# A change to a kernel

A Trainium2 kernel in raw Bass. Each change is traced through the code before it is run; then its result is given, and at the end why.

## The inputs

From the reference program:

~~~python
D_MODEL = 1024
BATCH = 1
SEQ = 256
DEPTH = 2
HEAD_DIM = 64
ROPE_DIM = HEAD_DIM // 4
ROPE_THETA = 500000.0
NORM_EPS = 1e-6
Q_BLOCK = 128
SCALE = HEAD_DIM ** -0.5
NEG = -1e30
FORCE = 1e9
NSA_HEADS = 5
CMP_BLOCK = 32
CMP_STRIDE = 16
CMP_HIDDEN = 128
SLC_BLOCK = 64
SLC_TOPN = 16
WIN = 512
DSA_HEADS = 5
IDX_HEADS = 8
IDX_DIM = 32
IDX_ROPE_DIM = IDX_DIM // 4
DSA_TOPK_MAX = 256
DIL_PAIRS = ((128, 1), (512, 4), (2048, 16))
DIL_HEADS_PER_GROUP = 2
DIL_HEADS = len(DIL_PAIRS) * DIL_HEADS_PER_GROUP
DIL_KEYS = DIL_PAIRS[0][0] // DIL_PAIRS[0][1] + 1
D_MIX = (NSA_HEADS + DSA_HEADS + DIL_HEADS) * HEAD_DIM
D_FF = 2816
CONV_WIDTH = 3
IN_SPLITS = (
    NSA_HEADS * HEAD_DIM,
    HEAD_DIM, HEAD_DIM,
    HEAD_DIM, HEAD_DIM,
    HEAD_DIM, HEAD_DIM,
    3 * NSA_HEADS,
    DSA_HEADS * HEAD_DIM, HEAD_DIM, HEAD_DIM,
    IDX_HEADS * IDX_DIM, IDX_DIM, IDX_HEADS,
    DIL_HEADS * HEAD_DIM, DIL_HEADS * HEAD_DIM, DIL_HEADS * HEAD_DIM,
)
DEPTH_2 = 1
def setup_inputs(seed=0):
    out = dict(first_inputs(seed))
    for name, value in second_inputs(seed + 1).items():
        if name != "x":
            out[name + "_2"] = value
    return out
def setup_inputs(seed=0):
    import zlib
    import numpy as np
    out = dict(_drawn_inputs(seed))
    spreads = {}
    factors = {'cmp_pos': 4.847,
     'conv_b': 3.905,
     'lru_b_a_2': 64.0,
     'lru_b_x_2': 52.181,
     'hgrn_norm_2': 3.982,
     'lru_conv_b_2': 4.097}
    for name, (base, spread) in spreads.items():
        noise = np.random.default_rng([zlib.crc32(name.encode()), seed]).standard_normal(out[name].shape)
        drawn = base * np.exp(spread * noise) if base else spread * noise
        out[name] = jnp.asarray(drawn.astype(out[name].dtype))
    for name, factor in factors.items():
        out[name] = (out[name] * factor).astype(out[name].dtype)
    return out
~~~

## The kernel

This version passes the check below. Parts that the changes do not touch are left out, as marked.

~~~python
from contextlib import ExitStack
from itertools import zip_longest
import numpy as np
import concourse.bass as bass
from concourse import mybir
F32 = mybir.dt.float32
F32R = mybir.dt.float32r
BF16 = mybir.dt.bfloat16
ALU = mybir.AluOpType
ACT = mybir.ActivationFunctionType
AX = mybir.AxisListType
D = 1024
# ... lines 13 to 15 left out
NEG = -1e30
# ... lines 17 to 22 left out
BRANCHES = (3, 1, 0, 2)
# ... lines 24 to 51 left out
def stream_plan():
    plan = []
# ... lines 54 to 68 left out
        for half in range(2):
# ... lines 70 to 84 left out
        self.owner.prev = (self.sem, self.n)
# ... lines 86 to 95 left out
        self.e, self.counting, self.seen, self.prev = e, counting, {}, None
    def wait_ge(self, sem, value):
        if self.seen.get(sem.name, 0) < value:
            self.e.wait_ge(sem, value)
            self.seen[sem.name] = value
# ... lines 101 to 105 left out
def program(nc, wst, prm, msk, prm2, gains, lvl, x, out):
    ctx = ExitStack()
    with ctx:
# ... lines 109 to 112 left out
        plan = stream_plan()
        tile_at = {entry[1:5]: m for m, entry in enumerate(plan)}
# ... lines 115 to 122 left out
        hb2 = sb("hb2", [128, 8, 2, L], F32R)
# ... lines 124 to 130 left out
        rl = sb("rl", [128, 2, 512])
# ... lines 132 to 143 left out
        PB = [ctx.enter_context(nc.psum_tensor(f"pb{i}", [128, 512], F32)) for i in range(8)]
# ... lines 145 to 170 left out
        half = take(8)
# ... lines 172 to 179 left out
        gs = take(32)[:, 0:30].rearrange("p (t g) -> p t g", t=2)
        m8 = take(8)
        hx, h2, h3 = take(32), take(32), take(32)
        h5 = take(80)
        kcm = take(32)
        ce = take(160)
        cev = ce.rearrange("p (t h n) -> p t h n", t=2, h=5)
        cm, cd = take(10), take(10)
        cmv = cm.rearrange("p (t h) -> p t h", t=2)
        cdv = cd.rearrange("p (t h) -> p t h", t=2)
        den, nm, co = take(42), take(42), take(42)
        f6, w6, z4 = take(6), take(6), take(4)
        g0 = gs.rearrange("p t (h b) -> p t h b", b=3)
# ... lines 193 to 213 left out
        spread_r = rl[:, 1, 0:L]
# ... lines 215 to 227 left out
        def signals(owner, names):
            return [Signal(owner, sem(n)) for n in names.split()]
        (warm_mm, half_used, used, turned, mm_qk, mm_idx, mm_cmp, mm_kv, mm_cs, mm_score, mm_pt, mm_val, mm_last, mm_ce,
         mm_small, mm_level, spread) = pe_all = signals(
# ... lines 232 to 244 stand in the diff
        s_xh = [sem("s_x0"), sem("s_x1")]
        s_prm, s_msk, s_out, s_prm2, s_lvl, s_gb = (sem(n) for n in ("s_prm", "s_msk", "s_out", "s_prm2", "s_lvl", "s_gb"))
        def is_raw(m):
            return plan[m][0] == "raw"
        order = [m for m in range(NT) if not is_raw(m)]
        nth = {m: n for n, m in enumerate(order)}
        def landed(m):
            return s_raw[m % RAW], 16 * (m // RAW + 1)
        def on_pool(m):
            _, l, name, j, _, _ = plan[m]
            if l < 2:
# ... lines 256 to 262 stand in the diff
            return nth[m] % SPL
        def slot_before(m):
            return order[nth[m] - SPL] if nth[m] >= SPL else None
# ... lines 266 to 278 left out
        def full(slot, c, scale=1.0):
            return (c, 128, scale, [(slot, 0, 0, 128)])
# ... lines 281 to 299 left out
        SL, WI, DI, DS, NS = "slc", "win", "dil", "dsa", "nsa"
# ... lines 301 to 305 left out
        jobs = {2 * p + i: job for p, pair in enumerate(pairs) for i, job in enumerate(pair)}
        LAST = len(pairs) - 1
        THIRD = 8
        def halves_of(p):
            return [2 * p + i for i in range(len(pairs[p]))]
        def end_of(p):
            return 2 * p + len(pairs[p]) - 1
        def segment(k, h, t):
            if k in (SL, WI):
                return 21 * t + 2 * place[NS][h] + (k == WI), R + h // 2, 64 * (h % 2), C_VW if k == WI else C_VS
# ... lines 316 to 318 left out
        def feature(k, h):
            return {NS: h, DS: 5 + (h - 1) % 5, DI: 10 + h}[k]
        def weights_at(j):
            i = 2 * (j // 2 % 3) + j % 2
            return E[:, i, :] if i < 4 else XN[:, 0, 512 * (i - 4):512 * (i - 4) + 512]
        def turned_at(j):
# ... lines 325 to 330 stand in the diff
        def columns(j):
            return [segment(q, h, jobs[j][1])[0] for q, h in segments(j)]
        OUTB = {(0, 0): 4, (1, 0): 5, (0, 1): 0, (1, 1): 1}
# ... lines 334 to 347 left out
        def last_down(l, t, n):
            m = tile_at[l, "down", LAST_DOWN[l], 0]
            return used[m] if t and n else half_used[m, t, n]
# ... lines 351 to 364 left out
        def tensor_program(e):
# ... lines 366 to 522 left out
                def transposed(first, last):
                    for n in range(first, last + 1):
                        b = PAIRB[n]
                        bank_free(b)
                        for i, (c, w, _, _) in enumerate(turn_pairs[n]):
                            for t in range(2):
                                mm = e.transpose(PB[b][0:w, i * L + t * 128:i * L + t * 128 + 128], P[:, t, c:c + w], ident)
                        mm.then_inc(*mm_qk(l, n))
                        free[b] = qk(l, n)
# ... lines 532 to 603 left out
            def attention(l, transposed, evicted):
# ... lines 605 to 610 left out
                def mask_of(j):
                    k, t, hs = jobs[j]
# ... lines 613 to 618 left out
                def score_products(j):
                    k, t, hs = jobs[j]
# ... lines 621 to 630 left out
                def scores(p):
                    js = halves_of(p)
                    q.wait_ge(s_msk, 16)
                    for j in js:
                        k, t, hs = jobs[j]
                        n, ns = 128 * (t + 1), len(segments(j))
                        kept = [SW] if k == NS else [KB] if k == DS else [KD + h // 2 for h in hs]
# ... lines 638 to 650 left out
                                    mm.then_inc(*mm_score(l, j))
                    for j in js:
                        free[j % 2] = exped[l, j]
# ... lines 654 to 660 stand in the diff
                        mm.then_inc(*mm_pt(l, j))
                        free[b] = pt_done(j)[l, j]
                def value_products(j):
                    k, t, hs = jobs[j]
                    segs = segments(j)
                    for h in hs:
# ... lines 667 to 669 left out
                        ops = [(P[:, kt, segment(s, g, t)[3]:segment(s, g, t)[3] + 64],
                                turned_at(j)[:, 128 * (i * (t + 1) + kt):128 * (i * (t + 1) + kt) + 128])
                               for i, (s, g) in enumerate(segs) if g == h for kt in range(t + 1)]
                        if k == NS:
                            ops.append((vbd[:, h, :], QT[0:80, CT, 128 * t:128 * t + 128]))
                        for i, (vv, pp) in enumerate(ops):
                            yield o, vv, pp, i == 0, i == len(ops) - 1
                def values(p, *banks):
                    js = halves_of(p)
# ... lines 679 to 689 left out
                def hidden_turned():
                    q.wait_ge(*cmp_v[l, "hidden"])
# ... lines 692 to 695 left out
                def keys_and_values():
                    q.wait_ge(*cmp_v[l, "gelu"])
# ... lines 698 to 702 left out
                def compressed_scores():
                    q.wait_ge(*cmp_v[l, "vbd"])
# ... lines 705 to 720 left out
                def last_values():
                    m = tile_at[l, "in", 5, 0]
                    wh, wl = (w[:, 0:512].rearrange("p (k c) -> p k c", k=8) for w in parts(m))
                    weights_ready(m)
                    bank_free(7)
                    o = PB[7][0:64, 0:256]
                    for k in range(8):
                        q.wait_ge(*n1[k])
                        e.matmul(o, wh[:, k, :], hh[:, k, :], start=k == 0, stop=False)
                        e.matmul(o, wh[:, k, :], hl[:, k, :], start=False, stop=False)
                        mm = e.matmul(o, wl[:, k, :], hh[:, k, :], start=False, stop=k == 7)
                    mm.then_inc(*used(m))
                def last_values_turned():
                    q.wait_ge(*last_v[l])
                    for t in range(2):
                        mm = e.transpose(PB[7][:, 256 + 64 * t:320 + 64 * t], rl[0:64, 0, 128 * t:128 * t + 128],
                                         ident[0:64, 0:64])
                    mm.then_inc(*mm_last(l))
                    free[7] = dve[l, "last values"]
# ... lines 740 to 750 left out
                turned(0)
# ... lines 752 to 754 left out
                turned(1)
# ... lines 756 to 763 left out
                turned(2)
                part(3, 1, 0)
                values(1)
                values(2)
                turned(3)
                scores(4)
# ... lines 770 to 776 stand in the diff
                q.wait_ge(*roped_g[l, "qc"])
                transposed(11, 12)
# ... lines 779 to 789 stand in the diff
                out_half(0, 0, 1)
                turned(7)
                out_half(1, 0, 0)
                turned(8)
                q.wait_ge(*dve[l, "last values"])
                values(7, 7)
                turned(9)
# ... lines 797 to 799 left out
                free[4], free[5], free[6], free[7] = (mix_hl[l, b] for b in range(4))
# ... lines 801 to 808 left out
            def second_block():
# ... lines 810 to 812 left out
                tok = [tile_at[2, "tok", 0, k] for k in range(2)]
# ... lines 814 to 830 left out
                def products(i):
                    left = ks if i == 7 else W[i % 2]
                    q.wait_ge(*level_w[i])
# ... lines 834 to 908 left out
                def branch(n, half):
                    m = tile_at[2, "branch", BRANCHES[n], half]
# ... lines 911 to 973 left out
        def scalar_program(e):
# ... lines 975 to 983 left out
            def ahead(*tile):
                split(two_on(*tile))
            def square_half(n, h):
                ss = norm_of[n][:, 0:4]
                for t in range(2):
                    q.wait_ge(*stream_ready(n, t, h))
                    e.activation(squared(n, t, h), X[:, t, 512 * h:512 * h + 512], ACT.Square,
                                 scale=1.0 / 32, accum_out=ss[:, 2 * t + h:2 * t + h + 1]).then_inc(*squares(n, t, h))
            def high_half(n, h, gain):
                q.wait_ge(s_prm, 16)
                for b in (2 * h, 2 * h + 1):
                    q.wait_ge(*turned[n, b])
                    for i in range(2):
                        k = 2 * b + i
                        a = e.activation(hh[:, k, :], PB[TURNB[n[0]][h][b % 2]][:, i * L:i * L + L], ACT.Copy,
                                         scale=gain[:, k:k + 1])
                    a.then_inc(*hh_done(n, b))
            def diagonal(n):
                for t in range(2):
                    q.wait_ge(*powed[n, t])
                    e.activation(PT[:, 0, 128 * t:128 * t + 128], ident, ACT.Copy,
                                 scale=norm_of[n][:, 6 + t:7 + t]).then_inc(*diag(n, t))
            def layer(l):
                def project(b, t, bank):
# ... lines 1008 to 1010 left out
                    e.activation(P[:, t, c0:c0 + w], PB[bank][:, 0:w], ACT.Copy,
                                 scale=norm_of["n1", l][:, 6 + t:7 + t]).then_inc(*proj0(l, b, t))
                def transposed(n):
                    b = PAIRB[n]
                    q.wait_ge(*mm_qk[l, n])
                    for i, (c, w, scale, copies) in enumerate(turn_pairs[n]):
                        for slot, r0, r1, rows in copies:
                            a = e.activation(QT[r1:r1 + rows, slot, :], PB[b][r0:r0 + rows, i * L:i * L + L], ACT.Copy,
                                             scale=scale)
                    a.then_inc(*qk_a(l, n))
                def indexer(t):
                    n = 128 * (t + 1)
                    q.wait_ge(*mm_idx[l, t])
                    for h in range(4):
# ... lines 1025 to 1028 left out
                        e.activation(rl[:, h % 2, 0:2 * n], PB[4 + h][:, 0:2 * n], ACT.Relu,
                                     scale=0.0625).then_inc(*relu(l, t, h))
# ... lines 1031 to 1071 left out
                if l == 0:
                    e.activation(lam6[0], par("lam"), ACT.Abs).then_inc(*act())
                    q.wait_ge(*q.prev)
                    e.activation(lam6[1], lam6[0], ACT.Exp, scale=-1.0).then_inc(*act("lam"))
                for j in range(11):
                    ahead(l, "up", j, 0)
                    for i in range(2):
                        q.wait_ge(*(used if i else half_used)[tile_at[l, "up", j, 0]])
                        if j:
                            q.wait_ge(*ff_conv[l, j - 1])
                        e.activation(ua[:, i, :], PB[i][:, L:2 * L], ACT.Copy).then_inc(*ff_low(l, j, i))
                    ahead(l, "up", 11 + j, 0)
                    if j:
                        q.wait_ge(*gl_done[tile_at[l, "down", j - 1, 0]])
                    q.wait_ge(*ff_sum[l, j, "scaled"])
                    for i in range(2):
                        f = 2 * j + i
                        e.activation(cc[:, i, :], ua[:, i, :], ACT.Identity, scale=cw[:, 3 * f + 2:3 * f + 3],
                                     bias=cbp[:, f:f + 1]).then_inc(*ff_cc(l, j, i))
                    if j:
                        q.wait_ge(*ff_glu[l, j - 1])
                    for i in range(2):
                        q.wait_ge(*(used if i else half_used)[tile_at[l, "up", 11 + j, 0]])
                        e.activation(uu[:, i, :], PB[2 + i][:, L:2 * L], ACT.Copy).then_inc(*ff_low(l, j, 2 + i))
                    if 0 < j < 10:
                        ahead(l, "down", j - 1, 0)
                    q.wait_ge(*ff_conv[l, j])
                    e.activation(th[:, :, :], cc[:, :, :], ACT.Tanh, scale=0.5).then_inc(*ff_tanh(l, j))
                    q.wait_ge(*ff_glu[l, j])
                    if j >= 2:
                        q.wait_ge(*used[tile_at[l, "down", j - 2, 0]])
# ... lines 1103 to 1110 stand in the diff
                        if p >= 3:
                            q.wait_ge(*mm_pt[l, end_of(p - 3)])
                        if k == DI and t == 0:
                            c = segment(k, hs[0], t)[0]
                            e.activation(weights_at(j)[:, 0:3 * n], PB[b][:, 0:3 * n], ACT.Exp, bias=nm[:, c:c + 1],
                                         accum_out=den[:, c:c + 1]).then_inc(*exped(l, j))
                            continue
                        for i, s in enumerate(columns(j)):
# ... lines 1119 to 1124 stand in the diff
                        if pt_done(j) is pt_v:
                            continue
                        q.wait_ge(*mm_pt[l, j])
                        if p >= 2:
                            q.wait_ge(*mm_val[l, p - 2])
                        e.activation(turned_at(j)[:, 0:n], PB[2 + j % 2][:, 0:n], ACT.Copy).then_inc(*pt_a(l, j))
                def shares():
                    for i in range(2):
                        s = segment(DI, i, 1)[0]
                        q.wait_ge(*dve[l, i, "least"])
                        e.activation(f6[:, 3 * i:3 * i + 3], nm[:, s:s + 3], ACT.Exp, scale=-1.0,
                                     bias=z4[:, i:i + 1]).then_inc(*act(l, i, "share"))
                def mixed(b):
                    q.wait_ge(*mm_val[l, 5 if b < 2 else LAST])
                    e.activation(hh[:, 2 * b:2 * b + 2, :], PB[4 + b][:, :].rearrange("p (k q) -> p k q", k=2),
                                 ACT.Copy).then_inc(*mix_hh(l, b))
                ahead(l, "in", 2, 0)
                q.wait_ge(*cmp_v[l, "gelu in"])
# ... lines 1143 to 1180 stand in the diff
                weights(9)
                turned(7)
                turned(8)
                ahead(l, "out", 1, 0)
                turned(9)
                mixed(2)
                mixed(3)
            def post_square(n, t, c, done):
                q.wait_ge(*done(t, c))
                e.activation(E[:, 2 * t + c, :], PB[DOWNB[t, c]][:, :], ACT.Square, scale=1.0 / 32,
                             accum_out=norm_of[n][:, 2 * t + c:2 * t + c + 1]).then_inc(*squares(n, t, c))
            def keep_y(n, src):
                if n >= 2:
                    q.wait_ge(*used[tile_at[2, "branch", BRANCHES[n - 2], 1]])
                e.activation(gh[:, n % 2, :, :], src, ACT.Copy).then_inc(*gh_done("y", n))
            def second_block():
# ... lines 1197 to 1205 left out
                for b in range(4):
                    q.wait_ge(*dve["scaled", b])
                    q.wait_ge(*used[tile_at[2, "tok", 0, b // 2]])
                    e.activation(hh[:, 2 * b:2 * b + 2, :], scaled[:, 2 * b:2 * b + 2, :], ACT.Copy).then_inc(*hh_done("in", b))
                ahead(2, "in", 4, 0)
                for t in range(2):
                    q.wait_ge(*used[tile_at[2, "tok", 0, 1]])
                    e.activation(vt[:, t, :], PB[4 + t][:, 0:256], ACT.Copy, scale=norm_of[n][:, 6 + t:7 + t])
                    q.wait_ge(*dve["half scales"])
                    e.activation(g1[:, t, :], PB[4 + t][:, 256:512], ACT.Tanh,
                                 scale=norm_of[n][:, t:t + 1]).then_inc(*act("tokens", t))
                def scan_branch():
                    ab, l1 = dd
                    q.wait_ge(*used[tile_at[2, "in", 4, 0]])
                    e.activation(ab, halves(6), ACT.Abs).then_inc(*act())
                    q.wait_ge(*q.prev)
                    e.activation(l1, ab, ACT.Exp, scale=-1.0).then_inc(*act())
# ... lines 1223 to 1262 left out
                for f in range(2):
                    a = e.activation(xc[:, f, :], PB[0][:, 256 * f:256 * f + 256], ACT.Identity,
                                     scale=lcw[:, 4 * f + 3:4 * f + 4], bias=lcb[:, f:f + 1])
                a.then_inc(*act("xc"))
                ahead(2, "in", 1, 0)
                q.wait_ge(*used[tile_at[2, "in", 1, 0]])
                e.activation(cc[:, :, :], halves(1), ACT.Copy)
                e.activation(th[:, :, :], halves(1), ACT.Square).then_inc(*act("gelu in"))
                ahead(2, "in", 2, 0)
                q.wait_ge(*dve["gelu in"])
                e.activation(th[:, :, :], th[:, :, :], ACT.Tanh, scale=float(np.sqrt(2.0 / np.pi))).then_inc(*act("gelu"))
                q.wait_ge(*used[tile_at[2, "in", 2, 0]])
                e.activation(xp, halves(2), ACT.Copy).then_inc(*act("pool in"))
# ... lines 1276 to 1284 left out
                e.activation(aa, T_r, ACT.Exp).then_inc(*act("a"))
# ... lines 1286 to 1288 left out
                q.wait_ge(*used[tile_at[2, "in", 8, 0]])
                e.activation(pr, halves(0), ACT.Copy).then_inc(*act("conv in"))
# ... lines 1291 to 1293 left out
                for f in range(2):
                    a = e.activation(cv[:, f, :], pr[:, f, :], ACT.Copy, scale=scw[:, 3 * f + 2:3 * f + 3])
                a.then_inc(*act("conv"))
                q.wait_ge(*dve["lru square"])
                e.activation(xc, xc, ACT.Sqrt, scale=-1.0).then_inc(*act("lru root"))
# ... lines 1299 to 1301 left out
                def merged_high(half):
                    for b in (2 * half, 2 * half + 1):
                        q.wait_ge(*mm_small["merged", b])
                        e.activation(merged_at(b)[0], halves(MERGEB[half][b % 2]), ACT.Copy,
                                     scale=0.5).then_inc(*hh_done("merged", b))
                going = True
                for n, k in enumerate(BRANCHES):
# ... lines 1309 to 1314 stand in the diff
                                q.wait_ge(*mm_small["pool"])
                                q.wait_ge(*dve["pool diff"])
                                for f in range(2):
                                    a = e.activation(s4[:, f, :], PB[6][:, 256 * f:256 * f + 256], ACT.Copy,
                                                     scale=psc[:, f:f + 1])
# ... lines 1320 to 1322 left out
                            if n == 3 and qq == 3:
                                merged_high(0)
                            for t in range(2) if qq % 2 else ():
                                q.wait_ge(*(used if t else half_used)[tile_at[2, "gate", k, qq]])
                                if n >= 2:
                                    q.wait_ge(*(b_used[0, qq // 2, t] if n == 2 else b_used[1, qq // 2, t, "sum"]))
# ... lines 1329 to 1335 stand in the diff
                ahead(2, "out", 0, 0)
                merged_high(1)
                ahead(2, "out", 1, 0)
                ahead(2, "out", 0, 1)
                summed_by = lambda t, n: (used if t else half_used)[tile_at[2, "out", n, 1]]
# ... lines 1341 to 1350 left out
                for j in range(16):
                    ahead(2, "up", j, 0)
                    z = (cc, th)[j % 2][:, :, :]
                    q.wait_ge(*ff_glu[2, j])
                    if j >= 2:
                        q.wait_ge(*used[tile_at[2, "down", j - 2, 0]])
                    e.activation(gh[:, j % 2, :, :], z, ACT.Copy).then_inc(*gh_done(tile_at[2, "down", j, 0]))
# ... lines 1358 to 1366 left out
        def vector_program(e):
            q = VQ
            def split(m):
# ... lines 1370 to 1373 left out
                if slot_before(m) is not None:
                    q.wait_ge(*used[slot_before(m)])
                e.tensor_tensor(wlo[:, split_slot(m), 0:w], raw[:, m % RAW, 0:w], whi[:, split_slot(m), 0:w].bitcast(F32),
                                ALU.subtract).then_inc(*lo_v(m))
            def ahead(*tile):
                split(two_on(*tile))
# ... lines 1380 to 1443 left out
            def layer(l):
# ... lines 1445 to 1450 left out
                def transposed(n):
                    b = PAIRB[n]
                    q.wait_ge(*mm_qk[l, n])
                    for i, (c, w, scale, copies) in enumerate(turn_pairs[n]):
                        for slot, r0, r1, rows in copies:
                            v = e.tensor_scalar(QT[r1:r1 + rows, slot, :], PB[b][r0:r0 + rows, i * L:i * L + L], scale, None,
                                                ALU.mult)
                    v.then_inc(*qk_v(l, n))
# ... lines 1459 to 1476 left out
                def selection(t, first, last):
                    n = 128 * (t + 1)
                    q.wait_ge(*dve[l, t, "indexed"])
                    for _ in range(first, last):
                        q.wait_ge(*q.prev)
                        e.max(m8, sc[:, t, 0:n]).then_inc(*dve())
                        q.wait_ge(*q.prev)
                        e.match_replace(sc[:, t, 0:n], m8, sc[:, t, 0:n], -3e38).then_inc(*dve(l, t, "chosen"))
# ... lines 1485 to 1530 left out
                rope(e, q, rt, dve, roped(l, "ik"), C_IQ, 9, 32, 4, "cosi", "sini")
                q.wait_ge(*roped[l, "ik"])
# ... lines 1533 to 1541 stand in the diff
                    s = QT[64 * c:64 * c + 64, KCV, :]
                    q.wait_ge(*dve[l, "E zero"])
                    q.wait_ge(*qk_v[l, 2])
# ... lines 1545 to 1548 left out
                for c in range(2):
                    o = PT[:, c, 0:256].rearrange("p (j n) -> p j n", j=16)
                    for hf in range(2):
                        sap = E[:, c, 16 * hf:16 * hf + 256].rearrange("p (n j i) -> p i j n", n=16, j=8, i=2)[:, 0, :, :]
                        pos = par(f"pos{l}")[:, 16 * c + 8 * hf:16 * c + 8 * hf + 8].unsqueeze(2).broadcast_to([128, 8, 16])
# ... lines 1554 to 1565 left out
                transposed(6)
                transposed(8)
                q.wait_ge(*mm_cmp[tile_at[l, "c", 1, 0]])
# ... lines 1569 to 1584 stand in the diff
                                    h3[:, 16:32].unsqueeze(1).broadcast_to([128, 5, 16]), 0.5, None, ALU.mult)
                    e.tensor_scalar(h2[:, 0:16], h3[:, 0:16], 0.5, None, ALU.mult).then_inc(*cmp_v(l, "gelu"))
                    e.memset(kcm, 0.0).then_inc(*dve(l, "kcm"))
                def compressed():
# ... lines 1589 to 1593 left out
                    e.tensor_tensor(vbd[:, :, :], PB[4][0:80, 384:448].unsqueeze(1).broadcast_to([80, 5, 64]),
                                    par("blk")[0:80, :].rearrange("p (h d) -> p h d", h=5), ALU.mult).then_inc(*cmp_v(l, "vbd"))
                def compressed_scores():
                    q.wait_ge(*mm_cs[l])
                    e.tensor_tensor(cev, PB[5][:, 0:192].rearrange("p (t h n) -> p t h n", t=2, h=6)[:, :, 0:5, :],
                                    par("cmask").rearrange("p (t n) -> p t n", t=2).unsqueeze(2).broadcast_to([128, 2, 5, 16]),
                                    ALU.add).then_inc(*cmp_v(l, "scores"))
# ... lines 1601 to 1639 stand in the diff
                divided(3)
                selection(0, 3, 8)
                select()
# ... lines 1643 to 1664 stand in the diff
                divided(9)
                turned(8)
                turned(9)
                mixed(2)
                mixed(3)
# ... lines 1670 to 1680 left out
                for j in range(11):
# ... lines 1682 to 1689 left out
                    e.tensor_tensor(ua, ua, spread_r.unsqueeze(1).broadcast_to([128, 2, L]),
                                    ALU.mult).then_inc(*ff_sum(l, j, "scaled"))
                    ahead(l, "up", 11 + j, 0)
                    for i in range(2):
                        f = 2 * j + i
                        ap, c = ua[:, i, :], cc[:, i, :]
                        q.wait_ge(*ff_cc[l, j, i])
# ... lines 1697 to 1699 left out
                        e.scalar_tensor_tensor(c[:, 2:L], ap[:, 0:L - 2], cw[:, 3 * f:3 * f + 1], c[:, 2:L], ALU.mult,
                                               ALU.add).then_inc(*(ff_conv(l, j) if i else dve()))
                    if 0 < j < 10:
                        ahead(l, "down", j - 1, 0)
                    q.wait_ge(*ff_tanh[l, j])
# ... lines 1705 to 1708 left out
                    e.scalar_tensor_tensor(th[:, :, :], th[:, :, :], 0.5, uu, ALU.mult, ALU.mult).then_inc(*ff_glu(l, j))
                    m = tile_at[l, "down", j, 0]
                    q.wait_ge(*gh_done[m])
                    e.tensor_tensor(gl[:, j % 2, :, :], th[:, :, :], gh[:, j % 2, :, :].bitcast(F32),
                                    ALU.subtract).then_inc(*gl_done(m))
# ... lines 1714 to 1720 left out
            def attention(l):
                def highest(p):
                    for j in halves_of(p):
                        k, t, hs = jobs[j]
                        b, n, ns = j % 2, 128 * (t + 1), len(segments(j))
                        q.wait_ge(*mm_score[l, j])
                        if k == DI and t == 0:
                            c = columns(j)[0]
                            e.tensor_reduce(nm[:, c:c + 1], PB[b][:, 0:3 * n], AX.X, ALU.max, negate=True).then_inc(*maxed(l, j))
                            continue
                        at_ = columns(j)
                        e.tensor_reduce(nm[:, at_[0]:at_[-1] + 1], PB[b][:, 0:ns * n].rearrange("p (h n) -> p h n", n=n),
                                        AX.X, ALU.max, negate=True).then_inc(*maxed(l, j))
                def divided(p):
                    for j in halves_of(p):
                        k, t, hs = jobs[j]
                        n = 128 * (t + 1)
# ... lines 1738 to 1752 stand in the diff
                            v = e.tensor_scalar(o, o, co[:, s:s + 1], None, ALU.mult)
                        v.then_inc(*normed(l, j))
                def shares():
# ... lines 1756 to 1759 left out
                    for i in range(2):
# ... lines 1761 to 1764 left out
                        e.tensor_tensor(w6[:, 3 * i:3 * i + 3], f, den[:, s:s + 3], ALU.mult).then_inc(*dve())
# ... lines 1766 to 1768 left out
                        e.reciprocal(z, z).then_inc(*dve())
                        q.wait_ge(*q.prev)
                        for j, c, g in ((2 * THIRD - 2 + i, 0, 0), (2 * THIRD - 2 + i, 1, 1), (2 * THIRD + i, 0, 2)):
                            w = weights_at(j)[:, 256 * c:256 * c + 256]
                            v = e.tensor_scalar(w, w, f[:, g:g + 1], z, ALU.mult, ALU.mult)
                            if g:
                                v.then_inc(*normed(l, j))
                def mixed(b):
                    q.wait_ge(*mix_hh[l, b])
                    o = slice(2 * b, 2 * b + 2)
                    e.tensor_tensor(hl[:, o, :], PB[4 + b][:, :].rearrange("p (k q) -> p k q", k=2),
                                    hh[:, o, :].bitcast(F32), ALU.subtract).then_inc(*mix_hl(l, b))
                def turned(p):
                    for j in halves_of(p):
                        n = len(segments(j)) * (jobs[j][1] + 1) * 128
                        if pt_done(j) is pt_v:
                            q.wait_ge(*mm_pt[l, j])
                            q.wait_ge(*mm_val[l, p - 2])
                            e.tensor_copy(turned_at(j)[:, 0:n], PB[2 + j % 2][:, 0:n]).then_inc(*pt_v(l, j))
                return highest, divided, shares, turned, mixed
            def post_gain(n, t, c, gain_at):
# ... lines 1790 to 1792 left out
                e.tensor_tensor(XN[:, t, cs], PB[DOWNB[t, c]][:, :], gb[:, cs], ALU.mult).then_inc(*b_used(n, t, c))
            def post_add(n, t):
                z = norm_of[n]
                q.wait_ge(*powed[n, t])
                q.wait_ge(*b_used[n, t, 1])
# ... lines 1798 to 1804 left out
            def second_block():
# ... lines 1806 to 1987 left out
                e.scalar_tensor_tensor(th[:, :, :], th[:, :, :], 1.0, cc[:, :, :], ALU.add, ALU.mult).then_inc(*dve("gelu"))
# ... lines 1989 to 2025 left out
                q.wait_ge(*used[tile_at[2, "in", 9, 0]])
# ... lines 2027 to 2044 left out
                def merged_low(half):
                    for b in (2 * half, 2 * half + 1):
                        high, low = merged_at(b)
                        q.wait_ge(*hh_done["merged", b])
                        e.scalar_tensor_tensor(low, halves(MERGEB[half][b % 2]), 0.5, high.bitcast(F32), ALU.mult,
                                               ALU.subtract).then_inc(*b_used("merged", b))
                going = True
                for n, k in enumerate(BRANCHES):
                    for half in range(2):
                        for qq in gates_of(n == 0, half):
                            ahead(2, "gate", k, qq)
                            if going:
                                going = next(deep, "end") != "end"
                            if n == 0 and qq == 0:
                                q.wait_ge(*act["pool out"])
                                keep_y(1, s4)
# ... lines 2061 to 2067 stand in the diff
                            keep_y(2, th[:, :, :])
                        for t in range(2):
                            c = slice(512 * half, 512 * half + 512)
                            q.wait_ge(*(used if t else half_used)[m])
                            q.wait_ge(*gated[n, half, t])
                            gt, ms = GT[:, n % 2, t, c], MT[:, t, c]
                            e.scalar_tensor_tensor(gt if n else ms, gt, 1.0, PB[branch_bank(n, half, t)][:, :], ALU.add,
                                                   ALU.mult).then_inc(*b_used(n, half, t))
# ... lines 2076 to 2081 stand in the diff
                ahead(2, "out", 0, 1)
                q.wait_ge(*dve["final"])
                post_gain("post1", 0, 0, 32)
# ... lines 2085 to 2101 left out
                for j in range(16):
# ... lines 2103 to 2108 left out
                    e.scalar_tensor_tensor(z, z, 0.0, z, ALU.max, ALU.mult).then_inc(*ff_glu(2, j))
                    q.wait_ge(*gh_done[m])
                    e.tensor_tensor(gl[:, j % 2, :, :], z, gh[:, j % 2, :, :].bitcast(F32), ALU.subtract).then_inc(*gl_done(m))
# ... lines 2112 to 2258 left out
def lay_weights(inputs, plan):
# ... lines 2260 to 2265 left out
    mixed = np.r_[0:320, 384:640, 320:384, 640:1024]
# ... lines 2267 to 2295 left out
def lay_params(inputs):
# ... lines 2297 to 2317 left out
    cm = np.where((ends[None, :] <= q[:, None]) & (np.arange(16) < 15)[None, :], 0.0, NEG)
# ... lines 2319 to 2382 left out
~~~

## The check

Each version is built for the chip and then run in the instruction-level simulator with its race detector on. The run must end, and the outputs must be finite and agree with the reference within bounds. A version can fail by a data race, a semaphore race, a deadlock, NaN or inf, wrong values, a read of memory that it has not written, or a refusal by the build. The simulator fills memory that was never written with NaN and refuses most reads of bytes that still belong to an earlier tile.

## Change 1, to the kernel above

~~~diff
--- before.py
+++ after.py
@@ -232,13 +232,13 @@
             TQ, "warm_mm half_used used turned mm_qk mm_idx mm_cmp mm_kv mm_cs mm_score mm_pt mm_val mm_last mm_ce "
                 "mm_small mm_level spread")
         (hi, squares, diag, hh_done, proj0, qk_a, gate_exp, relu, tanh_h, exped, pt_a, last_v, ce_turned, mix_hh, act,
-         ff_low, ff_cc, ff_tanh, gh_done, gated) = act_all = signals(
+         ff_low, ff_cc, ff_tanh, gh_done, gated, normed_a) = act_all = signals(
             SQ, "hi squares diag hh_done proj0 qk_a gate_exp relu tanh_h exped pt_a last_v ce_turned mix_hh act "
-                "ff_low ff_cc ff_tanh gh_done gated")
+                "ff_low ff_cc ff_tanh gh_done gated normed_a")
         (lo_v, x_new, mean_sq, hl_done, proj1, roped, qk_v, zeroed, pos_done, scored, cmp_v, maxed, normed, selected,
-         mix_hl, pt_v, dve, ff_sum, ff_conv, ff_glu, gl_done, level_w, picked, b_used) = dve_all = signals(
+         mix_hl, pt_v, dve, ff_sum, ff_conv, ff_glu, gl_done, level_w, picked, b_used, divisor) = dve_all = signals(
             VQ, "lo_v x_new mean_sq hl_done proj1 roped qk_v zeroed pos_done scored cmp_v maxed normed selected "
-                "mix_hl pt_v dve ff_sum ff_conv ff_glu gl_done level_w picked b_used")
+                "mix_hl pt_v dve ff_sum ff_conv ff_glu gl_done level_w picked b_used divisor")
         lo_g, powed, zero_g, roped_g, ones_set, pool = pool_all = signals(GQ, "lo_g powed zero_g roped_g ones_set pool")
         every = [*pe_all, *act_all, *dve_all, *pool_all]
         s_raw = [sem(f"s_raw{i}") for i in range(RAW)]
@@ -256,7 +256,7 @@
                 return name == "out" or name == "in" and j in (2, 3, 5)
             if name == "gate":
                 return BRANCHES.index(j) < 2 or plan[m][4] % 2 == 0
-            return name == "branch" or name == "out" and plan[m][4] == 0 or name == "tok" and plan[m][4] == 1
+            return name == "branch" or name == "out" and j == 0 or name == "tok" and plan[m][4] == 1
         def lo_of(m):
             return lo_g if on_pool(m) else lo_v
         def split_slot(m):
@@ -325,6 +325,8 @@
             return XN[:, 1, 512 * (j % 2):512 * (j % 2) + 512] if j // 2 % 2 else PT[:, j % 2, :]
         def pt_done(j):
             return pt_v if j > 8 and j % 2 else pt_a
+        def norm_done(j):
+            return normed_a if jobs[j][0] == NS and (j % 2 or len(jobs[j][2]) == 1 and jobs[j][1] == 0) else normed
         def segments(j):
             k, t, hs = jobs[j]
             return [(q, h) for h in hs for q in ((SL, WI) if k == NS else (k,))]
@@ -654,7 +656,7 @@
                 def turned(p):
                     for j in halves_of(p):
                         b, n = 2 + j % 2, len(segments(j)) * (jobs[j][1] + 1) * 128
-                        q.wait_ge(*normed[l, j])
+                        q.wait_ge(*norm_done(j)[l, j])
                         bank_free(b)
                         for c in range(0, n, 128):
                             mm = e.transpose(PB[b][:, c:c + 128], weights_at(j)[:, c:c + 128], ident)
@@ -770,7 +772,6 @@
                 part(3, 1, 1)
                 values(3)
                 scores(5)
-                last_values()
                 turned(4)
                 scores(6)
                 evicted(3)
@@ -779,11 +780,12 @@
                 values(4, 6)
                 turned(5)
                 scores(7)
-                last_values_turned()
+                last_values()
                 values(5)
                 turned(6)
                 free[4], free[5] = mix_hl[l, 0], mix_hl[l, 1]
                 scores(8)
+                last_values_turned()
                 out_half(0, 0, 0)
                 values(6)
                 scores(9)
@@ -1103,8 +1105,8 @@
                     e.activation(gh[:, j % 2, :, :], th[:, :, :], ACT.Copy).then_inc(*gh_done(tile_at[l, "down", j, 0]))
                 ahead(l, "down", 9, 0)
             def attention(l, transposed, project):
-                def weights(p):
-                    for j in halves_of(p):
+                def weights(p, i=None):
+                    for j in halves_of(p) if i is None else halves_of(p)[i:i + 1]:
                         k, t, hs = jobs[j]
                         b, n = j % 2, 128 * (t + 1)
                         q.wait_ge(*maxed[l, j])
@@ -1119,6 +1121,16 @@
                             a = e.activation(weights_at(j)[:, i * n:i * n + n], PB[b][:, i * n:i * n + n], ACT.Exp,
                                              bias=nm[:, s:s + 1], accum_out=den[:, s:s + 1])
                         a.then_inc(*exped(l, j))
+                def divided(p):
+                    for j in halves_of(p):
+                        if norm_done(j) is normed:
+                            continue
+                        n = 128 * (jobs[j][1] + 1)
+                        q.wait_ge(*divisor[l, j])
+                        for i, s in enumerate(columns(j)):
+                            o = weights_at(j)[:, i * n:i * n + n]
+                            a = e.activation(o, o, ACT.Copy, scale=co[:, s:s + 1])
+                        a.then_inc(*normed_a(l, j))
                 def turned(p):
                     for j in halves_of(p):
                         n = len(segments(j)) * (jobs[j][1] + 1) * 128
@@ -1143,38 +1155,43 @@
                 e.activation(h3, h2, ACT.Tanh, scale=float(np.sqrt(2.0 / np.pi))).then_inc(*tanh_h(l))
                 weights(0)
                 ahead(l, "in", 2, 1)
+                divided(0)
                 weights(1)
-                q.wait_ge(*cmp_v[l, "less max"])
-                e.activation(ce, ce, ACT.Exp).then_inc(*act(l, "ce"))
+                q.wait_ge(*cmp_v[l, "below max"])
+                e.activation(ce, ce, ACT.Exp, scale=-1.0).then_inc(*act(l, "ce"))
+                divided(1)
                 project(2, 0, 6)
                 project(2, 1, 7)
                 turned(0)
                 weights(2)
                 ahead(l, "in", 3, 0)
+                divided(2)
                 q.wait_ge(*mm_ce[l])
                 e.activation(QT[0:80, CT, :], PB[5][0:80, 0:256], ACT.Copy).then_inc(*ce_turned(l))
                 turned(1)
                 weights(3)
                 transposed(9)
+                divided(3)
                 turned(2)
                 turned(3)
                 weights(4)
-                ahead(l, "in", 3, 1)
                 project(3, 0, 6)
                 project(3, 1, 7)
-                weights(5)
+                weights(5, 0)
                 turned(4)
+                weights(5, 1)
+                transposed(11)
                 weights(6)
-                ahead(l, "in", 5, 0)
+                ahead(l, "in", 3, 1)
+                turned(5)
+                weights(7)
                 q.wait_ge(*used[tile_at[l, "in", 5, 0]])
                 q.wait_ge(*scored[l, 0, 3])
                 e.activation(rl[0:64, 0, 0:256], PB[7][0:64, 0:256], ACT.Copy).then_inc(*last_v(l))
-                transposed(11)
-                turned(5)
-                weights(7)
                 mixed(0)
                 mixed(1)
                 turned(6)
+                ahead(l, "in", 5, 0)
                 weights(8)
                 shares()
                 ahead(l, "out", 0, 0)
@@ -1309,6 +1326,8 @@
                     for half in range(2):
                         for qq in gates_of(n == 0, half):
                             ahead(2, "gate", k, qq)
+                            if n == 0 and qq == 3:
+                                ahead(2, "branch", k, 0)
                             if going:
                                 going = next(deep, "end") != "end"
                             if n == 0 and qq == 0:
@@ -1329,7 +1348,8 @@
                                 e.activation(GT[:, n % 2, t, 512 * (qq // 2):512 * (qq // 2) + 512],
                                              PB[gate_bank(n, qq // 2, t)][:, :], ACT.Tanh,
                                              scale=0.5).then_inc(*gated(n, qq // 2, t))
-                        ahead(2, "branch", k, half)
+                        if n or half:
+                            ahead(2, "branch", k, half)
                         if n == 1 and half:
                             q.wait_ge(*dve["lru out"])
                             keep_y(2, th[:, :, :])
@@ -1533,9 +1553,7 @@
                 rope(e, q, rt, dve, roped(l, "kb"), C_KB, 1, 64, 8, "cosh", "sinh")
                 ahead(l, "in", 1, 0)
                 q.wait_ge(*gate_exp[l])
-                e.tensor_scalar(gs, gs, 1.0, None, ALU.add).then_inc(*dve())
-                q.wait_ge(*q.prev)
-                e.reciprocal(gs, gs).then_inc(*dve(l, "gates"))
+                e.tensor_scalar(gs, gs, 1.0, None, ALU.add).then_inc(*dve(l, "gates"))
                 e.memset(E[:, 0:2, 0:272], 0.0).then_inc(*dve(l, "E zero"))
                 transposed(2)
                 for c in range(2):
@@ -1569,16 +1587,16 @@
                 e.tensor_copy(hidden, PB[4][:, 0:256]).then_inc(*cmp_v(l, "hidden"))
                 selection(1, 0, 2)
                 def gelu_in():
+                    hp = PB[4][:, 256:288]
                     q.wait_ge(*mm_kv[l, "hidden"])
-                    e.tensor_copy(hx, PB[4][:, 256:288]).then_inc(*cmp_v(l, "hx"))
+                    e.tensor_copy(hx, hp).then_inc(*cmp_v(l, "hx"))
                     q.wait_ge(*q.prev)
-                    e.tensor_tensor(h2, hx, hx, ALU.mult).then_inc(*dve())
+                    e.scalar_tensor_tensor(h2, hp, 0.044715, hx, ALU.mult, ALU.mult).then_inc(*dve())
                     q.wait_ge(*q.prev)
-                    e.tensor_scalar(h2, h2, 0.044715, 1.0, ALU.mult, ALU.add).then_inc(*dve())
-                    q.wait_ge(*q.prev)
-                    e.tensor_tensor(h2, h2, hx, ALU.mult).then_inc(*cmp_v(l, "gelu in"))
+                    e.scalar_tensor_tensor(h2, h2, 1.0, hp, ALU.add, ALU.mult).then_inc(*cmp_v(l, "gelu in"))
                 def gelu():
                     q.wait_ge(*tanh_h[l])
+                    q.wait_ge(*cmp_v[l, "hx"])
                     e.scalar_tensor_tensor(h3, h3, 1.0, hx, ALU.add, ALU.mult).then_inc(*dve())
                     q.wait_ge(*q.prev)
                     e.tensor_scalar(h5.rearrange("p (h n) -> p h n", h=5),
@@ -1601,39 +1619,36 @@
                     q.wait_ge(*q.prev)
                     e.tensor_reduce(cmv, cev, AX.X, ALU.max).then_inc(*dve())
                     q.wait_ge(*q.prev)
-                    e.tensor_scalar(cm, cm, -1e29, None, ALU.max).then_inc(*dve())
-                    q.wait_ge(*q.prev)
-                    e.tensor_tensor(cev, cev, cmv.unsqueeze(3).broadcast_to([128, 2, 5, 16]),
-                                    ALU.subtract).then_inc(*cmp_v(l, "less max"))
+                    e.scalar_tensor_tensor(cev, cmv.unsqueeze(3).broadcast_to([128, 2, 5, 16]), -1e29, cev, ALU.max,
+                                           ALU.subtract).then_inc(*cmp_v(l, "below max"))
                 def compressed_softmax():
                     q.wait_ge(*act[l, "ce"])
                     e.tensor_reduce(cdv, cev, AX.X, ALU.add).then_inc(*dve())
                     q.wait_ge(*q.prev)
-                    e.tensor_scalar(cd, cd, 1e-30, None, ALU.max).then_inc(*dve())
+                    q.wait_ge(*dve[l, "gates"])
+                    e.scalar_tensor_tensor(cdv, cdv, 1e-30, g0[:, :, :, 0], ALU.max, ALU.mult).then_inc(*dve())
                     q.wait_ge(*q.prev)
                     e.reciprocal(cd, cd).then_inc(*dve())
-                    q.wait_ge(*q.prev)
-                    q.wait_ge(*dve[l, "gates"])
-                    e.tensor_tensor(cdv, cdv, g0[:, :, :, 0], ALU.mult).then_inc(*dve())
                     q.wait_ge(*q.prev)
                     e.tensor_tensor(cev, cev, cdv.unsqueeze(3).broadcast_to([128, 2, 5, 16]),
                                     ALU.mult).then_inc(*cmp_v(l, "softmax"))
                 highest, divided, shares, turned, mixed = attention(l)
                 gelu_in()
+                selection(1, 2, 3)
                 highest(0)
                 gelu()
-                selection(1, 2, 3)
+                selection(1, 3, 4)
                 compressed()
                 divided(0)
-                selection(1, 3, 4)
                 highest(1)
                 compressed_scores()
+                divided(1)
                 selection(1, 4, 6)
-                divided(1)
                 compressed_softmax()
                 highest(2)
-                selection(1, 6, 8)
+                selection(1, 6, 7)
                 divided(2)
+                selection(1, 7, 8)
                 highest(3)
                 selection(0, 0, 3)
                 transposed(10)
@@ -1643,22 +1658,22 @@
                 highest(4)
                 divided(4)
                 highest(5)
+                turned(4)
                 divided(5)
-                turned(4)
+                transposed(12)
                 highest(6)
                 divided(6)
-                transposed(12)
                 turned(5)
                 highest(7)
+                mixed(0)
+                mixed(1)
+                highest(8)
                 c0, w = BLOCKS[5]
                 q.wait_ge(*mm_last[l])
                 for t in range(2):
                     v = e.tensor_scalar(P[:, t, c0:c0 + w], PB[7][:, 256 + 64 * t:320 + 64 * t],
                                         norm_of[n1][:, 6 + t:7 + t], None, ALU.mult)
                 v.then_inc(*dve(l, "last values"))
-                mixed(0)
-                mixed(1)
-                highest(8)
                 shares()
                 highest(9)
                 turned(7)
@@ -1738,15 +1753,19 @@
                         at_ = columns(j)
                         if k == DI:
                             at_ = at_[0:1]
-                        cv_ = co[:, at_[0]:at_[-1] + 1]
+                        cv_, dv_ = co[:, at_[0]:at_[-1] + 1], den[:, at_[0]:at_[-1] + 1]
                         q.wait_ge(*exped[l, j])
-                        e.reciprocal(cv_, den[:, at_[0]:at_[-1] + 1]).then_inc(*dve())
+                        if k == NS:
+                            q.wait_ge(*dve[l, "gates"])
+                            e.tensor_tensor(cv_.rearrange("p (h b) -> p h b", b=2), dv_.rearrange("p (h b) -> p h b", b=2),
+                                            g0[:, t, hs[0]:hs[-1] + 1:2, 1:3], ALU.mult).then_inc(*dve())
+                            q.wait_ge(*q.prev)
+                            e.reciprocal(cv_, cv_).then_inc(*divisor(l, j))
+                            if norm_done(j) is normed_a:
+                                continue
+                        else:
+                            e.reciprocal(cv_, dv_).then_inc(*dve())
                         q.wait_ge(*q.prev)
-                        if k == NS:
-                            cw_ = cv_.rearrange("p (h b) -> p h b", b=2)
-                            q.wait_ge(*dve[l, "gates"])
-                            e.tensor_tensor(cw_, cw_, g0[:, t, hs[0]:hs[-1] + 1:2, 1:3], ALU.mult).then_inc(*dve())
-                            q.wait_ge(*q.prev)
                         w = 3 * n if k == DI else n
                         for i, s in enumerate(at_):
                             o = weights_at(j)[:, i * w:i * w + w]
@@ -2061,7 +2080,8 @@
                         if n == 3 and half:
                             merged_low(0)
                         m = tile_at[2, "branch", k, half]
-                        ahead(2, "branch", k, half)
+                        if n < 3 or not half:
+                            ahead(2, "branch", k, half)
                         if n == 1 and half:
                             q.wait_ge(*dve["lru"])
                             e.scalar_tensor_tensor(th[:, :, :], th[:, :, :], 0.5, T_r, ALU.mult, ALU.mult).then_inc(*dve("lru out"))
@@ -2076,6 +2096,7 @@
                             if n:
                                 q.wait_ge(*q.prev)
                                 e.tensor_tensor(ms, ms, gt, ALU.add).then_inc(*b_used(n, half, t, "sum"))
+                ahead(2, "branch", BRANCHES[3], 1)
                 ahead(2, "out", 0, 0)
                 merged_low(1)
                 ahead(2, "out", 1, 0)
~~~

### Trace

**Step 1. The hunks.**
- Signals: adds `normed_a` (scalar) and `divisor` (vector).
- `on_pool`: in the second block, pool's `out` tiles change from index 4 equal 0 to `j == 0`.
- `norm_done(j)`: selects `normed_a` for NS jobs with odd `j` or a single head at t=0. Tensor `turned` waits on it.
- Tensor order: `last_values` moves after `scores(7)`, `last_values_turned` after `scores(8)`; bank 7, `rl[0:64,0]`, `hh`, `hl`.
- Scalar: `weights(p, i)`, a new `divided(p)` over `weights_at(j)` and `co`, negated `ce` exponent, reordered calls.
- Scalar second block: one `ahead` of branch 0 moves to gate `qq == 3`.
- Vector: `gs` stays un-inverted; GELU reads PSUM bank 4; softmax fused; calls reordered; `divided` multiplies, then inverts.
- Vector second block: the last branch `ahead` moves behind the loop.

**Step 2. Gate algebra.** `gs` is now 1+e, the reciprocal of the old gate. NS `divided` forms `den*(1+e)` and then `reciprocal`, the same quotient as gate/den. `compressed_softmax` forms `max(cd,1e-30)*(1+e)`, inverts it and multiplies `cev`. A fully masked row gives cd=0, a product near 1e-30, a finite reciprocal, and 0 times that. Both printed consumers of `g0` are converted and both wait on `dve[l, "gates"]`. Any use of `g0` in left-out lines cannot be judged.

**Step 3. Compressed exponent.** `max(cmv,-1e29) - cev` has the opposite sign to before, and scalar applies `scale=-1.0`. A masked entry gives about +1e30 and exp(-1e30)=0; a wholly masked row gives -1e29+1e30=9e29 and again 0. The rename is matched: `cmp_v(l, "below max")` against `cmp_v[l, "below max"]`. In the STT, `cmv` is broadcast over 16 and `cev` is contiguous, so each operand is reducible to 10 by 16. Whether the builder limits this instruction to fewer free dimensions is not printed, and the Trainium skill does not say. This stays a small risk.

**Step 4. GELU from PSUM.** (0.044715·hp)·hx, then (h2+1)·hp, equals the old cubic. Each instruction has one PSUM input, which fits the PSUM page's limit of one tensor input from PSUM per VectorE instruction. Could tensor overwrite bank 4 during the longer read? `keys_and_values` waits on `cmp_v[l, "gelu"]`, which comes after both reads. A left-out tensor line releasing bank 4 on `"hx"` would expose a bank conflict; no printed line does so.

**Step 5. Which jobs use normed_a.** An NS segment pair at t=1 has 2·256=512 columns, one head per job, so five jobs. At t=0 four segments of 128 fit, two heads, so three jobs. Eight NS jobs occupy pairs 0 to 3 if they come first, as `pt_done` and `THIRD` suggest, though the pair list is left out. Scalar calls `divided` for exactly 0, 1, 2 and 3. The vector version skips its multiply for the `normed_a` jobs after `divisor(l, j)`, so each job has a single normaliser.

**Step 6. Order of scalar normalising.** Scalar writes the weights with Exp and later reads and writes them with Copy. Queue order alone would not prove completion. Vector waits `exped[l, j]` before computing `co`, and increments `divisor` on the reciprocal; scalar waits `divisor[l, j]`. That chain covers both `co` and the weights. Tensor then waits `norm_done(j)`. A per-partition pointer scale is an operand that ACTIVATE takes.

**Step 7. Cycles for pairs 0 to 3.** Scalar `divided(0)` needs vector `divided(0)`, which follows `compressed()`. The old `weights(1)` already waited for `highest(1)`, after the same work. `divided(1)` needs `exped` for jobs 2 and 3, already issued, and `compressed_scores`, which the preceding `"below max"` wait needs too. `divided(2)` precedes the `mm_ce` wait; vector finishes `compressed_softmax` first and needs nothing later from scalar. For `divided(3)`, vector needs `transposed(10)`. Tensor shows only `part(3, 1, 0)`, `values(1)` and `values(2)` between `turned(2)` and `turned(3)`; the old vector order needed `transposed(10)` before `divided(3)`, hence before tensor `turned(3)`. It is therefore issued by tensor before `turned(2)`, and `values(2)` waiting on scalar `turned(2)` closes no ring.

**Step 8. Pairs 4 to 6.** Scalar issues `weights(5,0)`, `turned(4)`, `weights(5,1)`, `transposed(11)`, `weights(6)`. Tensor `turned(4)` needs vector `divided(4)`, before `highest(5)`. Vector `turned(4)` takes job 9, needing `mm_pt[9]` and not `divided(5)`. Tensor `scores(6)` needs `exped` 10, issued before scalar waits for `mm_qk[11]`. Would `transposed(11)` wait on bank 0, held until `weights(6)`? `PAIRB` is left out, so this is not settled. Scalar `turned(5)` needs vector `divided(5)` and tensor `turned(5)`, both free of `weights(7)`.

**Step 9. last_values.** Its weights are split by earlier stream work. `bank_free(7)` guards bank 7. Scalar copies to `rl` after `used[in,5,0]`; scalar `weights(7)` needs `scores(7)`, which tensor issues first. Does the later matmul still read `hh` when `mixed(0)` overwrites it? `mixed` waits `mm_val[l, 5]`, and `values(5)` follows `last_values`; matmuls complete in program order per the TensorE page, so those reads are over. `hl` is written only after `mix_hh`. `last_values_turned` waits `last_v`. Vector then runs `mixed(0)`, `mixed(1)`, `highest(8)` before `mm_last`; tensor reaches `scores(8)` first. `values(7, 7)` still waits for `"last values"`.

**Step 10. Tile splits.** Scalar `ahead(in,3,1)` and `ahead(in,5,0)` now follow the matching tensor use, or at least need nothing behind it. Pool's lines are left out; a pool split waiting on tile (in,5) before its `"qc"` rope would block `transposed(11, 12)`, but no such line is printed.

**Step 11. Second block.** `lo_of` follows `on_pool`, so waiters and writers agree. If the outs stream as (0,0),(1,0),(0,1),(1,1), vector now owns (1,0) and (1,1). `ahead(branch 3, 1)` and `ahead(out, 1, 0)` name those two; the first sits behind the last branch read, so its slot wait holds nothing up. For scalar, `if n or half` drops one call and `qq == 3` supplies it, provided `gates_of(True, 0)` yields 3; that function is left out. With all four gates first, its slot wait is for the last of them.

**Step 12. Weighing.** No printed line yields a certain fault. The remaining risks are a stall from the moved scalar `ahead` or from pool order, a bank 4 overlap, and the STT operand shape. The riskiest new access is scalar's in-place rescale of `weights_at(j)`, closed by `q.wait_ge(*divisor[l, j])`. The forecast is a pass, with deadlock the likeliest alternative.

Verdict before the run: it passes the check (chance of passing: 68 in 100).

### Result

The version passed the check. It also gave the right result on a Trainium2 chip.

## Why change 1 passed

A near version failed with a data race:

~~~text
RaceCondition: Single-core race (core 0)
WRITE(hb2) without proper synchronization with prior op READ(hb2) which is PE instruction #505, but this WRITE is only synchronized with PE instructions through #500.
Prior Instruction I-669 :  PE Matmult out=[dt.float32@pb7_set:[[512, 64], [1, 256]]] in=[dt.float32r@hb2_set:[[4096, 128], [1, 256]], dt.float32r@wlo_set+2048:[[6144, 128], [1, 64]]] start_tensor_calc=False stop_tensor_calc=False tile_size=(128, 64) tile_position=(0, 0) 
[cut]
~~~

From that version to this one:

~~~diff
--- before.py
+++ after.py
@@ -781,8 +781,8 @@
                 turned(5)
                 scores(7)
+                last_values()
                 values(5)
                 turned(6)
                 free[4], free[5] = mix_hl[l, 0], mix_hl[l, 1]
-                last_values()
                 scores(8)
                 last_values_turned()
@@ -1186,9 +1186,9 @@
                 turned(5)
                 weights(7)
-                mixed(0)
-                mixed(1)
                 q.wait_ge(*used[tile_at[l, "in", 5, 0]])
                 q.wait_ge(*scored[l, 0, 3])
                 e.activation(rl[0:64, 0, 0:256], PB[7][0:64, 0:256], ACT.Copy).then_inc(*last_v(l))
+                mixed(0)
+                mixed(1)
                 turned(6)
                 ahead(l, "in", 5, 0)
~~~

The likeliest break was the moved `last_values()`. It reads `hh` and `hl`, and `mixed` overwrites both with attention outputs.

Scalar `mixed(0)` and `mixed(1)` wait on `mm_val[l, 5]`. In this version `last_values()` is issued before `values(5)`, and matmuls complete in program order (TensorE page), so that wait covers its reads. Scalar also takes `q.wait_ge(*used[tile_at[l, "in", 5, 0]])`, raised by the last of those matmuls, before `mixed(0)`. Vector writes `hl` only after `mix_hh`.

The near version issued `last_values()` after `turned(6)`, behind `values(5)`, and ran scalar `mixed(0)` before the `used` wait. Reaching `mm_val[l, 5]` then said nothing about the later reads. The message shows that: the prior read, I-669, writes `pb7`, reads `hb2` and `wlo` with 64 columns, and has neither start nor stop. That fits `e.matmul(o, wl[:, k, :], hh[:, k, :], ...)` at k = 0. The write was ordered only through PE #500, short of #505. The part of the message shown does not name the writer; scalar `mixed(0)`, which both hunks of the repair order after those reads, is likely.

Either moved hunk alone would order these writes after the reads (not run). The rule, that a wait covers only work up to its own increment, comes from the message and the code.

The trace in hindsight. Step 9 decided it: it asked whether `hh` is overwritten while still being read, and closed that with `mm_val[l, 5]` and `values(5)` following `last_values`. It did not cite the second guard, the scalar `used` wait ahead of `mixed(0)`.



Steps 5, 8, 10 and 11 leaned on left-out lines: the pair list, `PAIRB`, the pool splits, `gates_of` and the plan order. The result settles the doubts left open: no build refusal of the fused STT shape (step 3), no bank 4 conflict (step 4), no stall at `transposed(11)` (step 8), and none from the moved splits (steps 10 and 11).

To carry over. When matmuls are moved later on the tensor queue, check that every overwrite of their operands waits, directly or through another engine, on an increment carried by the last of those matmuls, by a later matmul or transpose, or by a drain behind them; a wait on work now issued earlier no longer covers them.
